# A change to a kernel

A Trainium2 kernel in Tile for eight cores. Each change is traced through the code before it is run; then its result is given, and at the end why.

## The inputs

From the reference program:

~~~python
D_MODEL = 1024
BATCH = 1
SEQ = 2048
DEPTH = 1
SSM_WIDTH = 512
SSM_GROUP = 16
SSM_GROUPS = SSM_WIDTH // SSM_GROUP
SSM_STATE = 64
ATT_HEADS = 8
ATT_HEAD_DIM = 64
ATT_WIDTH = ATT_HEADS * ATT_HEAD_DIM
KV_LATENT = 128
IDX_HEADS = 4
IDX_HEAD_DIM = 64
TOPK_MAX = 256
Q_BLOCK = 128
FFN_HIDDEN = ((-(-8 * D_MODEL // 3) + 255) // 256) * 256
IN_SIZES = (SSM_WIDTH, ATT_WIDTH, KV_LATENT, IDX_HEADS * IDX_HEAD_DIM, IDX_HEAD_DIM, IDX_HEADS, D_MODEL, D_MODEL)
D_IN = sum(IN_SIZES)
EPS = 1e-6
kernel_name = "hybrid_s5_dsa_swiglu_adaln"
~~~

The reference program's inputs, by name, type and shape, before any split over the cores:

~~~text
x: bfloat16 [1, 2048, 1024]
c: bfloat16 [1, 1024]
w_mod: bfloat16 [1, 1024, 6144]
b_mod: bfloat16 [1, 6144]
norm1_g: bfloat16 [1, 1024]
w_in: bfloat16 [1, 1024, 3524]
ssm_a_re: bfloat16 [1, 32, 64]
ssm_a_im: bfloat16 [1, 32, 64]
ssm_log_dt: bfloat16 [1, 32]
ssm_b_re: bfloat16 [1, 32, 64, 16]
ssm_b_im: bfloat16 [1, 32, 64, 16]
ssm_c_re: bfloat16 [1, 32, 16, 64]
ssm_c_im: bfloat16 [1, 32, 16, 64]
ssm_d: bfloat16 [1, 512]
w_ssm_glu: bfloat16 [1, 512, 2048]
b_ssm_glu: bfloat16 [1, 2048]
kv_norm_g: bfloat16 [1, 128]
idx_k_norm_g: bfloat16 [1, 64]
w_uk: bfloat16 [1, 128, 8, 64]
w_uv: bfloat16 [1, 128, 8, 64]
w_attn_proj: bfloat16 [1, 512, 1024]
w_out: bfloat16 [1, 1024, 1024]
norm2_g: bfloat16 [1, 1024]
w_ffn_gate: bfloat16 [1, 1024, 2816]
w_ffn_up: bfloat16 [1, 1024, 2816]
w_ffn_down: bfloat16 [1, 2816, 1024]
final_g: bfloat16 [1024]
~~~

## The kernel

This version passes the check below. Parts that the changes do not touch are left out, as marked.

~~~python
import math
import numpy as np
import concourse.bass as bass
from concourse import mybir
from concourse.replica_groups import PhysicalAddress, get_dma_mask_from_physical, logical_to_physical_core_id
F32 = mybir.dt.float32
BF16 = mybir.dt.bfloat16
F16 = mybir.dt.float16
ACT = mybir.ActivationFunctionType
OP = mybir.AluOpType
AX = mybir.AxisListType
CORES = ("core_a", "core_b", "hbm")
GROUPS = [list(range(8))]
EPS = 1e-6
NEG = -1.0e30
MAGIC = 12582912.0
TWO_PI = 2.0 * math.pi
D, HID, TOPK = 1024, 2816, 256
C_XS, C_Q, C_IX, C_GA = 0, 512, 1024, 1476
N_IX = 452
SPAN = 2.0 ** 13
DELTA = SPAN * 2.0 ** -31
QS = 256.0
NEG_S = -3.0 * SPAN
NIT = 16
NST = 8
NITA = 15
RING = 6
NPRE = 4
def input_shard_spec():
    return {
        "w_mod": (None, None, CORES),
        "b_mod": (None, CORES),
    }
def kernel(tc, ins, outs):
    nc = tc.nc
    out = outs[0]
    vec, act, pool, pe, sp = nc.vector, nc.scalar, nc.gpsimd, nc.tensor, nc.sync
    import contextlib
    st = contextlib.ExitStack()
    with st:
        cst = st.enter_context(tc.sbuf_pool(name="cst", bufs=1))
        sml = st.enter_context(tc.sbuf_pool(name="sml", bufs=2))
        wk = st.enter_context(tc.sbuf_pool(name="wk", bufs=2))
        big = st.enter_context(tc.sbuf_pool(name="big", bufs=1))
        ring = st.enter_context(tc.sbuf_pool(name="ring", bufs=1))
        phase = contextlib.ExitStack()
        st.enter_context(phase)
        def newpool(name):
            phase.close()
            return phase.enter_context(tc.sbuf_pool(name=name, bufs=1, reuse_waits="tile"))
# ... lines 52 to 54 left out
        def T(shape, dt, name, p=cst, **kw):
            return p.tile(list(shape), dt, name=name, **kw)
        def mmps(name="mm"):
            return ps.tile([128, 512], F32, name=name, tag="mm")
        def allgather(dst, src, stream=None):
            with tc.collective(replica_groups=GROUPS, shared_outs=[dst], sems=1, stream=stream) as cc:
                (r,) = cc.sems
                n = len(src.shape) - 1
                f = " ".join("abcd"[:n])
                inc = cc.remote_dma_broadcast_einops(dst, src, remote_sem=r, repeat=f"R p {f} -> S p R {f}")
                cc.wait_inc(r, inc, acquire=[dst])
        def alltoall(dst, src, stream=None):
            with tc.collective(replica_groups=GROUPS, shared_outs=[dst], sems=1, stream=stream) as cc:
                (r,) = cc.sems
                inc = cc.remote_dma_broadcast_einops(
                    dst, src, remote_sem=r, rearrange="R (S c) f -> S (R c) f", sizes={"S": 8, "R": 8})
                cc.wait_inc(r, inc, acquire=[dst])
        ET = mybir.EngineType
# ... lines 73 to 87 left out
        def wview(name, c0=None, c1=None):
            v = ins[name][0]
            if c0 is not None:
                v = v[:, c0:c1]
            return v.rearrange("(k p) n -> p k n", p=128)
# ... lines 93 to 95 left out
        pool.memset(idf[:], 0.0)
        pool.affine_select(out=idf[:], in_=idf[:], compare_op=OP.not_equal, fill=1.0, base=0,
                           pattern=[[-1, 128]], channel_multiplier=1)
        mhalf = T([128, 8], F32, "mhalf")
# ... lines 100 to 109 left out
        def bcast(ap_1d, n, name):
            t = T([128, n], BF16, name)
            pool.dma_start(t[:], ap_1d.unsqueeze(0).broadcast_to([128, n]))
            return t
# ... lines 114 to 123 left out
        def rsqrt_pool(dst, src, w):
            pool.tensor_tensor(out=dst, in0=src, in1=mhalf[:, 0:w], op=OP.pow)
        tp = ps.tile([128, 512], BF16, name="tp", tag="mm")
# ... lines 127 to 130 left out
        vec.tensor_copy(cond2[:, :, 0], condf[:])
        vec.tensor_tensor(out=cond2[:, :, 1], in0=condf[:], in1=cond2[:, :, 0], op=OP.subtract)
        accA = T([128, 8, 128], F32, "accA", big)
        accB = T([128, 8, 256], F32, "accB", big, tag="accB")
# ... lines 135 to 140 left out
            vec.tensor_scalar(dst[:], ddB[:, :, 0:n], off, -DELTA, op0=OP.add, op1=OP.mult)
            vec.tensor_tensor(out=acc[:], in0=acc[:], in1=dst[:], op=OP.add)
        actc = T([128, 3], F32, "actc")
        vec.memset(actc[:, 2:3], -MAGIC)
        vec.memset(actc[:, 0:1], 0.25)
        vec.memset(actc[:, 1:2], MAGIC)
        cuts = (2.0 * TOPK - 1024 - 1.5, TOPK - 0.5)
        edges = (-7.5 * DELTA, 2048.5 * DELTA)
        nedge = T([128, 2], F32, "nedge")
        ncut = T([128, 1], F32, "ncut")
        cut4, edge4 = T([128, 4], F32, "cut4"), T([128, 4], F32, "edge4")
        for e in range(2):
            vec.memset(edge4[:, 2 * e:2 * e + 2], edges[e])
            for t in range(2):
                vec.memset(cut4[:, 2 * e + t:2 * e + t + 1], cuts[t])
        vec.memset(ncut[:], -cuts[0])
        for e in range(2):
            vec.memset(nedge[:, e:e + 1], -edges[e])
        pms = []
        for kh in range(2):
            pm = pl.tile([128, 1024], F32, name="pm", tag="pb")
            for i in range(6):
                for k in range(4 * kh, 4 * kh + 4):
                    pe.matmul(pm[:, 2 * i:2 * i + 2], lhsT=wmod[:, k, 128 * i:128 * i + 128], rhs=cond2[:, k, :],
                              start=(k % 4 == 0), stop=(k % 4 == 3))
            pms.append(pm[:, 0:12].rearrange("p (i t) -> p i t", t=2))
        tp2 = ps.tile([128, 512], BF16, name="tp2", tag="mm")
# ... lines 168 to 174 left out
        vec.tensor_tensor(out=m6[:, 1], in0=m6[:, 0], in1=pms[1], op=OP.add)
        vec.tensor_tensor(out=mod6[:], in0=m6[:, 1, :, 0], in1=pvec[:, 24:30], op=OP.add)
        vec.tensor_tensor(out=mod6[:], in0=mod6[:], in1=m6[:, 1, :, 1], op=OP.add)
# ... lines 178 to 189 left out
        def wtile(name, shape, view, after=None):
            t = T(shape, BF16, name, ring, tag="w", bufs=RING)
            if after is not None:
                vec.tensor_copy(t[:, 0, 0:1], after)
            sp.dma_start(t[:], view)
            return t
        pidg = pool.partition_id()
        def mine(name, pat):
            v = ins[name][0].rearrange("(g s) " + pat + " -> s g " + pat, s=8)
            return v[bass.ds(pidg, 1)].rearrange("o g " + pat + " -> (o g) " + pat)
# ... lines 200 to 222 left out
        vec.scalar_tensor_tensor(out=a1[:], in0=scale1, scalar=1.0, in1=pvec[:, 8:16], op0=OP.add, op1=OP.mult)
        gkm = T([128, 1], F32, "gkm")
        vec.tensor_reduce(out=gkm[:], in_=gk[:], axis=AX.X, op=OP.max, apply_absolute_value=True)
        uh = T([128, 8, 256], BF16, "uh", big)
        ul = T([128, 8, 256], BF16, "ul", er)
        pts_ = [pl.tile([128, 1024], F32, name="pix", tag="pb") for _ in range(2)]
        trs = {}
        def xtrans(k):
            tx = mmps("tx")
            for k2 in range(2):
                for t in range(2):
                    pe.transpose(tx[:, 256 * k2 + 128 * t:256 * k2 + 128 * t + 128], xn[:, t, 128 * (k + k2):128 * (k + k2) + 128], idf[:])
                trs[k + k2] = tx[:, 256 * k2:256 * k2 + 256]
        def proj(k):
            for t in range(2):
                for i, u in enumerate((uh, ul)):
                    pe.matmul(pts_[t][:, 0:N_IX], lhsT=u[:, k, 128 * t:128 * t + 128], rhs=wix[:, k, :],
                              start=(k == 0 and i == 0), stop=(k == 7 and i == 1))
# ... lines 241 to 257 left out
        svt = ps.tile([128, 512], BF16, name="svt", tag="mm")
# ... lines 259 to 261 left out
        def xs_proj(gp, g2):
            if g2 == 0:
                pxs.append(mmps("px"))
            g = 2 * gp + g2
            for k in range(8):
                pe.matmul(pxs[gp][:, 256 * g2:256 * g2 + 256], lhsT=wxs[:, k, 128 * g:128 * g + 128], rhs=uh[:, k, :], start=(k == 0), stop=(k == 7))
        def xs_copy(gp):
            act.copy(xst[:, 2 * gp:2 * gp + 2, :].rearrange("p a b -> p (a b)"), pxs[gp][:])
# ... lines 270 to 286 left out
        def inv_norm(t):
            vec.tensor_scalar(s8[:, t], s8[:, t], 1e-30, None, op0=OP.add)
            rsqrt_pool(r8[:, t], s8[:, t], 4)
        kth = ps.tile([128, 1024], F16, name="kth", tag="mm")
# ... lines 291 to 299 left out
        KT = T([128, 8, 256], F16, "KT", big, tag="KT")
# ... lines 301 to 304 left out
        cth = ps.tile([128, 1024], F16, name="cth", tag="mm")
# ... lines 306 to 319 left out
        def q_ops(t):
# ... lines 321 to 325 left out
            def tr(src, dst):
                th = ps.tile([128, 512], F16, name="thq", tag="mm")
                for h in range(4):
                    pe.transpose(th[:, 128 * h:128 * h + 128], src[:, h].rearrange("p a b -> p (a b)"), idh[:])
                return lambda: act.copy(dst[:, :, 128 * t:128 * t + 128], th[:].rearrange("p (h q) -> p h q", h=4))
# ... lines 331 to 347 left out
        vec.tensor_tensor(out=wa[:], in0=s8[:], in1=r8[:], op=OP.mult)
# ... lines 349 to 353 left out
        vec.tensor_reduce(out=wsum[:], in_=wa[:], axis=AX.X, op=OP.add, apply_absolute_value=True)
# ... lines 355 to 365 left out
        vec.scalar_tensor_tensor(out=a2[:], in0=scale2, scalar=1.0, in1=pvec[:, 16:24], op0=OP.add, op1=OP.mult)
# ... lines 367 to 376 left out
        def low_edge():
            vec.tensor_scalar(wn[:], wrow[:], 0.0, None, op0=OP.min)
            vec.tensor_reduce(out=lo[:], in_=wn[:], axis=AX.X, op=OP.add)
            vec.tensor_scalar(lo[:], lo[:], gkm[:, 0:1], 8.02 * QS, op0=OP.mult, op1=OP.mult)
            vec.tensor_scalar(L0[:], lo[:], -(2.0 ** -10) * SPAN, None, op0=OP.add)
            vec.tensor_scalar(H0[:], lo[:], (1.0 - 2.0 ** -10) * SPAN, None, op0=OP.add)
        md = newpool("md")
        def pt_(name, shape=(128, 4)):
            return T(list(shape), F32, name, md)
        def ptt(o, a, b, op):
            pool.tensor_tensor(out=o, in0=a, in1=b, op=op)
        def pts(o, a, s1, s2, o1, o2=None):
            if o2 is None:
                pool.tensor_scalar(o, a, s1, None, op0=o1)
            else:
                pool.tensor_scalar(o, a, s1, s2, op0=o1, op1=o2)
        are, aim = svec[:, 0:4], svec[:, 4:8]
# ... lines 394 to 413 left out
        NP = 9
# ... lines 415 to 419 left out
        def outer(o, v, w):
            ptt(o, v.unsqueeze(1).broadcast_to([128, 4, NP]), w.unsqueeze(2).broadcast_to([128, 4, NP]), OP.mult)
# ... lines 422 to 443 left out
        tiles = ((accA, 128, 1024), (accB, 256, 2048))
# ... lines 445 to 460 left out
        def tables():
            act.activation(mg[:], mg[:], ACT.Exp)
            act.activation(trg[:].rearrange("p a g n -> p (a g n)"), angf, ACT.Sin, scale=TWO_PI)
            act.activation(lb[:], lba[:], ACT.Sin, scale=TWO_PI)
# ... lines 465 to 467 left out
        def ctab(i):
            tcp = ps.tile([128, 512], BF16, name="tcp", tag="mm")
            pe.transpose(tcp[:, 0:64], crow[:, i].rearrange("p a b -> p (a b)"), idb[0:64, 0:64])
            act.copy(crt[:, i].rearrange("p g c -> p (g c)"), tcp[:, 0:64])
            act.mul(crn[:, i].rearrange("p g c -> p (g c)"), tcp[:, 0:64], -1.0)
# ... lines 473 to 492 left out
        jkA = T([128, 1024], BF16, "jkA", md, tag="rl", bufs=3)
        def tiny(name, w=1):
            return T([128, w], F32, name, sml, tag=name, bufs=2)
        def countA(neg_thr, c):
            act.activation(jkA[:], accs[0], ACT.Sign, bias=neg_thr, accum_out=c)
        cs2 = T([128, 2, 2], F32, "cs2", sml)
# ... lines 499 to 526 left out
        ptt(tq[:], lm1[:], aim, OP.mult)
        ptt(cim[:], cim[:], tq[:], OP.subtract)
        ptt(cim[:], cim[:], den[:], OP.mult)
        def bc16(a):
            return a.unsqueeze(2).broadcast_to([128, 4, 16])
# ... lines 532 to 535 left out
        ptt(tb[:], bi[:], bc16(cim[:]), OP.mult)
        ptt(bbr[:], bbr[:], tb[:], OP.subtract)
        ptt(bbi[:], bi[:], bc16(cre[:]), OP.mult)
        ptt(tb[:], br[:], bc16(cim[:]), OP.mult)
        ptt(bbi[:], bbi[:], tb[:], OP.add)
        WET = T([128, 4, 8, 16], BF16, "WET", md)
        WSWT = T([128, 4, 8, 16], BF16, "WSWT", md)
        WY = T([128, 4, 9, 16], BF16, "WY", md)
        WY2 = T([128, 4, 9, 16], BF16, "WY2", md)
        def pair(dst, n, terms, op):
            os_ = []
            for q, (kd, coef) in enumerate(terms):
                o = T([128, 4, 9, 16], F32, f"pr{q}", md, tag=f"pr{q}")
                ptt(o[:, :, 0:n, :], coef.unsqueeze(2).broadcast_to([128, 4, n, 16]),
                    trg[:, kd, :, 0:n].unsqueeze(3).broadcast_to([128, 4, n, 16]), OP.mult)
                os_.append(o[:, :, 0:n, :])
            ptt(dst[:], os_[0], os_[1], op)
        pair(WET, 8, ((0, bbr[:]), (1, bbi[:])), OP.subtract)
        X = T([128, 4, 256], BF16, "X", big, tag="X")
        alltoall(X[:].rearrange("p g j -> p (g j)"), xst[:].rearrange("p g j -> p (g j)"))
        pair(WSWT, 8, ((1, bbr[:]), (0, bbi[:])), OP.add)
        for hf in (0, 1):
            ptt(lng[:, hf], lng[:, hf], lnrs[hf][:], OP.subtract)
        pair(WY, 9, ((2, crt[:, 0]), (3, crt[:, 1])), OP.subtract)
        def f_cst():
            act.activation(cst_t[:], lng[:], ACT.Sin, scale=TWO_PI)
        CTt, STt = cst_t[:, 0], cst_t[:, 1]
        wide = T([128, 2048], F32, "wide", md)
        w16 = wide[:].bitcast(F16)
        y16, j16 = w16[:, 0:2048], w16[:, 2048:4096]
        def countB(thr, c):
            vec.tensor_scalar(j16, y16, thr, None, op0=OP.is_ge, op1=OP.add, accum_out=c)
        wukT = T([128, 4, 128], BF16, "wukT", md, tag="dgd")
        qT = T([128, 4, 256], F16, "qT", md, tag="zc")
        qlat = T([128, 8, 256], F16, "qlat", big)
        qlv = qlat[:].rearrange("p (a b) j -> p a b j", b=2)
        def f_wuk():
            tw = ps.tile([128, 512], BF16, name="tw", tag="mm")
            for hp in range(4):
                pe.transpose(tw[:, 128 * hp:128 * hp + 128], wuk[:, 128 * hp:128 * hp + 128], idb[:])
            act.copy(wukT[:].rearrange("p a b -> p (a b)"), tw[:])
        def f_q(gp):
            pq = mmps("pq")
            for g2 in range(2):
                hp = 2 * gp + g2
                for k in range(8):
                    pe.matmul(pq[:, 256 * g2:256 * g2 + 256], lhsT=wq[:, k, 128 * hp:128 * hp + 128], rhs=uh[:, k, :],
                              start=(k == 0), stop=(k == 7))
            act.copy(qT[:, 2 * gp:2 * gp + 2, :].rearrange("p a b -> p (a b)"), pq[:])
        def f_ql(h2, hh):
            pa = mmps("pqa")
            for i in range(2):
                hp = 2 * hh + i
                pe.matmul(pa[:, 256 * i:256 * i + 256], lhsT=wukT[64 * h2:64 * h2 + 64, hp, :],
                          rhs=qT[64 * h2:64 * h2 + 64, hp, :], start=True, stop=True)
            act.mul(qlv[:, 2 * hh:2 * hh + 2, h2, :], pa[:].rearrange("p (a j) -> p a j", a=2), 0.125)
        sga = T([128, 8, 256], BF16, "sga", big, tag="qhl")
        sgb = T([128, 8, 256], BF16, "sgb", big)
        def f_gate(i, fp):
            dst = (sga, sgb)[i // 2]
            pg = mmps("pg")
            for f2 in range(2):
                for k in range(8):
                    c0 = 128 * (2 * fp + f2)
                    pe.matmul(pg[:, 256 * f2:256 * f2 + 256], lhsT=wg[i][:, k, c0:c0 + 128], rhs=uh[:, k, :],
                              start=(k == 0), stop=(k == 7))
            f0 = 4 * (i % 2) + 2 * fp
            act.activation(dst[:, f0:f0 + 2, :].rearrange("p a b -> p (a b)"), pg[:], ACT.Sigmoid)
        gbc = T([128, 3, D], BF16, "gbc", big)
        mrow = T([24, 128], BF16, "mrow")
        def f_row():
            tpm = ps.tile([128, 512], BF16, name="tpm", tag="mm")
            pe.transpose(tpm[0:24, 0:128], m24[:], idb[:])
            act.copy(mrow[:], tpm[0:24, 0:128])
            scr = nc.dram_tensor("gate_rows", [3, D], BF16).ap()
            sp.dma_start(scr.rearrange("i (k p) -> (i k) p", p=128), mrow[:])
            sp.dma_start(gbc[:], scr.unsqueeze(0).broadcast_to([128, 3, D]))
        wes = {}
        def f_we(src, nm):
            dst = T([128, 4, 128], BF16, nm, md, tag="wsw" if nm == "WSW" else nm)
            wes[nm] = dst
            tt_ = ps.tile([128, 512], BF16, name="tt_", tag="mm")
            for g in range(4):
                pe.transpose(tt_[:, 128 * g:128 * g + 128], src[:, g].rearrange("p l c -> p (l c)"), idb[:])
            act.copy(dst[:].rearrange("p g m -> p (g m)"), tt_[:])
        ss = {}
        WT = T([128, 4, 128], BF16, "WT", md)
        def f_toep():
            fpad = T([128, 4, 240], BF16, "fpad", md)
            ypad = T([128, 4, 256], BF16, "ypad", md)
            ss["pads"] = (fpad, ypad)
            pair(WY2, 9, ((3, crn[:, 0]), (2, crn[:, 1])), OP.add)
            pool.memset(fpad[:], 0.0)
            pool.memset(ypad[:], 0.0)
            ss["dgd"] = dgd = T([128, 4, 128], BF16, "dgd", md, tag="dgd")
            for g in range(4):
                pts(dgd[:, g, :], idf[:], svec[:, 8 + g:9 + g], None, OP.mult)
            pool.tensor_copy(fpad[:, :, 112:128], WET[:, :, 7, :])
            pool.tensor_copy(ypad[:, :, 128:256], WY[:, :, 0:8, :].rearrange("p g l c -> p g (l c)"))
        def f_ptz():
            (fpad, ypad), dgd = ss["pads"], ss["dgd"]
            ptz = pl.tile([128, 1024], F32, name="ptz", tag="pb")
            for g in range(4):
                for l in range(8):
                    pe.matmul(ptz[:, 128 * g:128 * g + 128], lhsT=fpad[:, g, 112 - 16 * l:240 - 16 * l],
                              rhs=ypad[:, g, 128 - 16 * l:256 - 16 * l], start=(l == 0), stop=False)
                pe.matmul(ptz[:, 128 * g:128 * g + 128], lhsT=idb[:], rhs=dgd[:, g, :], start=False, stop=True)
            act.copy(WT[:].rearrange("p g m -> p (g m)"), ptz[:, 0:512])
        def f_ep(gp):
            if gp == 0:
                ss["Ep"] = T([128, 4, 256], F32, "Ep", md, tag="Ep")
                ss["Zs"] = T([128, 4, 256], F32, "Zs", md, tag="lnr")
                pool.memset(ss["Zs"][:, :, 0:1], 0.0)
            pe1, pe2 = mmps("pe1"), mmps("pe2")
            for g2 in range(2):
                g = 2 * gp + g2
                pe.matmul(pe1[:, 256 * g2:256 * g2 + 256], lhsT=wes["WE"][:, g, :], rhs=X[:, g, :], start=True, stop=True)
                pe.matmul(pe2[:, 256 * g2:256 * g2 + 256], lhsT=wes["WSW"][:, g, :], rhs=X[:, g, :], start=True, stop=True)
            sl = slice(2 * gp, 2 * gp + 2)
            t1 = T([128, 512], F32, "t1", md, tag="rl", bufs=3)
            ev = ss["Ep"][:, sl].rearrange("p a b -> p (a b)")
            vec.tensor_tensor(out=ev, in0=pe1[:], in1=CTt[:, sl].rearrange("p a b -> p (a b)"), op=OP.mult)
            vec.tensor_tensor(out=t1[:], in0=pe2[:], in1=STt[:, sl].rearrange("p a b -> p (a b)"), op=OP.mult)
            ptt(ev, ev, t1[:], OP.add)
        def f_zs(gp):
            Ep, Zs = ss["Ep"], ss["Zs"]
            for g in (2 * gp, 2 * gp + 1):
                vec.tensor_tensor_scan(out=Zs[:, g, 1:256], data0=m8[:, g:g + 1].broadcast_to([128, 255]), data1=Ep[:, g, 0:255],
                                       initial=0.0, op0=OP.mult, op1=OP.add)
            if gp == 0:
                ss["zc"] = T([128, 4, 256], BF16, "zc", md, tag="zc")
                ss["zsn"] = T([128, 4, 256], BF16, "zsn", md, tag="zsn")
                pool.memset(ss["zc"][:, :, 0:1], 0.0)
                pool.memset(ss["zsn"][:, :, 0:1], 0.0)
# ... lines 670 to 672 left out
        gy = T([128, 4, 256], BF16, "gy", big, tag="xst")
        def f_y(gp):
            py = mmps("py")
            for g2 in range(2):
                g = 2 * gp + g2
                o = py[:, 256 * g2:256 * g2 + 256]
                pe.matmul(o, lhsT=WT[:, g, :], rhs=X[:, g, :], start=True, stop=False)
                pe.matmul(o, lhsT=WY[:, g, 1:9, :].rearrange("p l c -> p (l c)"), rhs=ss["zc"][:, g, :], start=False, stop=False)
                pe.matmul(o, lhsT=WY2[:, g, 1:9, :].rearrange("p l c -> p (l c)"), rhs=ss["zsn"][:, g, :], start=False, stop=True)
            act.activation(gy[:, 2 * gp:2 * gp + 2, :].rearrange("p a b -> p (a b)"), py[:], ACT.Gelu_apprx_tanh)
        from functools import partial as P_
        fill = {0: [f_row, f_wuk, P_(f_q, 0)], 1: [P_(f_q, 1)], 2: [P_(f_we, WET, "WE"), P_(f_ql, 0, 0)],
                3: [P_(f_we, WSWT, "WSW"), P_(f_ql, 0, 1)], 4: [f_cst], 5: [P_(f_ql, 1, 0)], 6: [P_(f_ql, 1, 1), f_toep],
                7: [P_(f_ep, 0)], 8: [P_(f_ep, 1), P_(f_gate, 0, 0)], 9: [P_(f_gate, 0, 1)], 10: [P_(f_zs, 0), P_(f_gate, 1, 0)],
                11: [P_(f_zs, 1), P_(f_gate, 1, 1)], 12: [P_(f_gate, 2, 0), P_(f_gate, 2, 1)],
                13: [f_ptz, P_(f_gate, 3, 0)], 14: [P_(f_gate, 3, 1), P_(f_y, 0)], 15: [P_(f_y, 1)]}
        nw = T([128, NIT + 1], F32, "nw", sml, bufs=1)
        ttA = tiny("ttA")
        vec.tensor_copy(y16, accs[1])
        for e in range(2):
            countB(edges[e], cs2[:, e, 1:2])
        ge, mlo, mhi = (tiny(nm, 4) for nm in ("ge", "mlo", "mhi"))
        lo2, hi2, wd2 = (tiny(nm, 2) for nm in ("lo2", "hi2", "wd2"))
        csf = cs2[:].rearrange("p e t -> p (e t)")
        vec.tensor_tensor(out=ge[:], in0=csf, in1=cut4[:], op=OP.is_ge)
        vec.tensor_scalar(mlo[:], ge[:], -1.0, -NEG, op0=OP.add, op1=OP.mult)
        vec.tensor_scalar(mhi[:], ge[:], -NEG, None, op0=OP.mult)
        vec.tensor_tensor(out=mlo[:], in0=mlo[:], in1=edge4[:], op=OP.add)
        vec.tensor_tensor(out=mhi[:], in0=mhi[:], in1=edge4[:], op=OP.add)
        vec.tensor_tensor(out=lo2[:], in0=mlo[:, 0:2], in1=mlo[:, 2:4], op=OP.max)
        vec.tensor_tensor(out=hi2[:], in0=mhi[:, 0:2], in1=mhi[:, 2:4], op=OP.min)
        vec.tensor_tensor(out=lo2[:], in0=lo2[:], in1=L0[:], op=OP.max)
        vec.tensor_tensor(out=hi2[:], in0=hi2[:], in1=H0[:], op=OP.min)
        vec.tensor_tensor(out=wd2[:], in0=hi2[:], in1=lo2[:], op=OP.subtract)
        wts = [T([128, NIT + 1], F32, f"wt{t}", sml, bufs=1) for t in range(2)]
        for t in (1, 0):
            vec.tensor_scalar(wts[t][:], pw2[:], wd2[:, t:t + 1], 0.5, op0=OP.mult, op1=OP.mult)
        wt1 = wts[1]
        tt1 = tiny("ttB")
        vec.tensor_tensor(out=tt1[:], in0=lo2[:, 1:2], in1=wt1[:, 0:1], op=OP.add)
        vec.tensor_scalar(nw[:], wts[0][:], -1.0, None, op0=OP.mult)
        vec.tensor_scalar(ttA[:], lo2[:, 0:1], -1.0, nw[:, 0:1], op0=OP.mult, op1=OP.add)
        loB = None
        state = [[ttA, wts[0], None], [tt1[:], wt1]]
        itA = [0]
        def stepA():
            i = itA[0]
            itA[0] += 1
            nt = state[0][0]
            c = tiny("cA")
            countA(nt[:, 0:1], c[:])
            sg_ = tiny("sgA")
            act.activation(sg_[:], c[:], ACT.Sign, bias=ncut[:, 0:1])
            state[0][2] = sg_
            if i + 1 < NITA:
                n2 = tiny("ntA")
                act.activation(n2[:], sg_[:], ACT.Identity, scale=nw[:, i + 1:i + 2], bias=nt[:, 0:1])
                state[0][0] = n2
        for i in range(NIT):
            tt, wt = state[1]
            ib = i % NST
            ix = ib if ib == NST - 1 else ib + 1
            c = tiny("cB")
            countB(tt, c[:])
            dl = tiny("dlB")
            vec.tensor_scalar(dl[:], c[:], cuts[1], wt[:, ib:ib + 1], op0=OP.is_ge, op1=OP.mult)
            tn = tiny("ttB")
            vec.scalar_tensor_tensor(out=tn[:], in0=dl[:], scalar=wt[:, ix:ix + 1], in1=tt, op0=OP.subtract, op1=OP.add)
            state[1][0] = tn[:]
            if ib == NST - 1:
                th_ = tiny("thB")
                vec.tensor_scalar(th_[:], tn[:], wt[:, ib:ib + 1], None, op0=OP.add)
                if loB is None:
                    ta = tiny("taB")
                    vec.scalar_tensor_tensor(out=ta[:], in0=tn[:], scalar=-1.0, in1=th_[:], op0=OP.mult, op1=OP.max)
                    th_ = ta
                fz = tiny("fzB")
                vec.tensor_scalar(fz[:], th_[:], 2.0 ** -10, 2.0 ** -23, op0=OP.mult, op1=OP.add)
                l2 = tiny("l2B")
                if loB is None:
                    vec.tensor_tensor(out=l2[:], in0=tn[:], in1=fz[:], op=OP.subtract)
                else:
                    vec.scalar_tensor_tensor(out=l2[:], in0=tn[:], scalar=fz[:, 0:1], in1=loB, op0=OP.subtract, op1=OP.add)
                w2 = tiny("w2B")
                vec.scalar_tensor_tensor(out=w2[:], in0=fz[:], scalar=2.0, in1=wt[:, ib:ib + 1], op0=OP.mult, op1=OP.add)
                if i + 1 < NIT:
                    wt = T([128, NIT + 1], F32, "wtB", sml, bufs=1)
                    vec.tensor_scalar(wt[:], pw2[:], w2[:, 0:1], 0.5, op0=OP.mult, op1=OP.mult)
                    loB = l2[:]
                    vec.tensor_scalar(y16, accs[1], loB, None, op0=OP.subtract)
                    state[1] = [wt[:, 0:1], wt]
                else:
                    state[1] = [l2, w2]
            if i < NITA - 2:
                stepA()
            for fn in fill.get(i, ()):
                fn()
        mbA = T([128, 1024], BF16, "mbA", big)
        mbB = T([128, 2048], BF16, "mbB", big)
        mbs = (mbA, mbB)
        def finish(t):
            tot = 1024 * (t + 1)
            if t == 0:
                sgh = tiny("sgh")
                vec.tensor_scalar(sgh[:], state[0][2][:], -1.0, 0.5, op0=OP.add, op1=OP.mult)
                loA = tiny("loA")
                vec.scalar_tensor_tensor(out=loA[:], in0=sgh[:], scalar=state[0][1][:, NITA - 1:NITA], in1=state[0][0][:],
                                         op0=OP.mult, op1=OP.subtract)
                state[0] = [loA, state[0][1][:, NITA - 1:NITA]]
            lo, wd_ = state[t]
            nhi = tiny(f"nhi{t}")
            vec.tensor_scalar(nhi[:], lo[:], -1.0, wd_[:, 0:1], op0=OP.mult, op1=OP.subtract)
            hi = tiny(f"hi{t}")
            vec.tensor_tensor(out=hi[:], in0=lo[:], in1=wd_[:, 0:1], op=OP.add)
            low = tiny(f"low{t}")
            vec.scalar_tensor_tensor(out=low[:], in0=wd_[:, 0:1], scalar=-0.5, in1=lo[:], op0=OP.mult, op1=OP.add)
            c = tiny(f"ch{t}", t + 1)
            def counts():
                jk = jkA if t == 1 else T([128, 1024], BF16, "jkC", at, tag="hn", bufs=2)
                for i in range(t + 1):
                    act.activation(jk[:], accs[t][:, 1024 * i:1024 * i + 1024], ACT.Sign, bias=nhi[:, 0:1], accum_out=c[:, i:i + 1])
            if t == 1:
                counts()
            eng = (pool, vec)[t]
            y = wide if t == 1 else T([128, 1024], F32, "yA", big, tag="KT")
            eng.tensor_scalar(y[:], accs[t], hi[:, 0:1], NEG, op0=OP.is_ge, op1=OP.mult)
            eng.tensor_tensor(out=y[:], in0=y[:], in1=accs[t], op=OP.add)
            yield
            if t == 0:
                counts()
                yield
            v9 = tiny(f"v9{t}", 9)
            vec.memset(v9[:, 8:9], NEG)
            vec.max(out=v9[:, 0:8], in_=y[:])
            yield
            rk = tiny(f"rk{t}")
            vec.tensor_scalar(rk[:], c[:, 0:1], -1.0, 2.0 * TOPK - 2.5 - tot, op0=OP.mult, op1=OP.add)
            if t == 1:
                vec.tensor_tensor(out=rk[:], in0=rk[:], in1=c[:, 1:2], op=OP.subtract)
            vec.tensor_scalar(rk[:], rk[:], 16.0, None, op0=OP.min)
            yield
            oh = tiny(f"oh{t}", 9)
            vec.tensor_scalar(oh[:], idx9[:], rk[:, 0:1], None, op0=OP.subtract)
            yield
            vec.tensor_tensor(out=oh[:], in0=oh[:], in1=oh[:], op=OP.mult)
            yield
            vec.scalar_tensor_tensor(out=oh[:], in0=oh[:], scalar=1.0, in1=v9[:], op0=OP.is_lt, op1=OP.mult)
            yield
            thr = tiny(f"thr{t}")
            vec.tensor_reduce(out=thr[:], in_=oh[:], axis=AX.X, op=OP.add)
            yield
            vec.tensor_tensor(out=thr[:], in0=thr[:], in1=low[:], op=OP.max)
            vec.tensor_scalar(mbs[t][:], accs[t], thr[:, 0:1], NEG, op0=OP.is_lt, op1=OP.mult)
        warm = tiny("warm")
        act.activation(warm[:], mhalf[:, 0:1], ACT.Exp)
        finB = finish(1)
        next(finB)
        wglu = [wtile(f"wglu{i}", [128, 2, 2048], wview("w_ssm_glu")[:, 2 * i:2 * i + 2, :]) for i in range(2)]
        wap = wtile("wap", [128, 4, 1024], wview("w_attn_proj"))
        wo = [wtile(f"wo{i}", [128, 4, 1024], wview("w_out")[:, 4 * i:4 * i + 4, :]) for i in range(2)]
        GY = T([128, 4, 256], BF16, "GY", big, tag="X")
        alltoall(GY[:].rearrange("p g j -> p (g j)"), gy[:].rearrange("p g j -> p (g j)"))
        yss = T([128, 8, 256], BF16, "yss", big)
        hb = T([128, 8], F32, "hb")
        pool.tensor_scalar(hb[:], pvec[:, 38:46], 0.5, None, op0=OP.mult)
        def glu(f):
            pv = mmps("pv")
            for half in range(2):
                for g in range(4):
                    c0 = 1024 * half + 128 * f
                    pe.matmul(pv[:, 256 * half:256 * half + 256], lhsT=wglu[g // 2][:, g % 2, c0:c0 + 128], rhs=GY[:, g, :],
                              start=(g == 0), stop=(g == 3))
            sg = T([128, 256], F32, "sg", wk, tag="w", bufs=11)
            act.activation(sg[:], pv[:, 256:512], ACT.Tanh, scale=0.5, bias=hb[:, f:f + 1])
            sv = T([128, 256], F32, "sv", wk, tag="w", bufs=11)
            act.activation(sv[:], pv[:, 0:256], ACT.Identity, bias=pvec[:, 30 + f:31 + f])
            svs[f] = (sg, sv)
        svs = {}
        def glu_gate(f):
            sg, sv = svs.pop(f)
            pool.tensor_scalar(sg[:], sg[:], 0.5, 0.5, op0=OP.mult, op1=OP.add)
            pool.tensor_tensor(out=sv[:], in0=sg[:], in1=sv[:], op=OP.mult)
            pool.tensor_tensor(out=yss[:, f, :], in0=sv[:], in1=sga[:, f, :], op=OP.mult)
        def logits_half(n, hf):
            t, h = heads[n]
            w = (128, 256)[t]
            rsl = 512 // w
            pb = pl.tile([128, 1024], F32, name="pb", tag="pb")
            for q2 in range(2):
                r0 = (hf * 2 + q2) * rsl
                pe.matmul(pb[:, 512 * q2:512 * q2 + 512], lhsT=qlat[:, h, 128 * t:128 * t + 128],
                          rhs=cT[:, r0:r0 + rsl, 0:w], start=True, stop=True)
            hs[n].setdefault("pb", []).append(pb)
        heads = [(t, h) for t in (1, 0) for h in range(8)]
        hs = [{} for _ in heads]
        logits_half(0, 0)
        logits_half(0, 1)
        stepA()
        stepA()
        while itA[0] < NITA:
            stepA()
        for f in range(4):
            glu(f)
            glu_gate(f)
        for _ in finB:
            pass
        finA = finish(0)
        next(finA)
        for f in range(4, 8):
            glu(f)
        at = newpool("at")
        attT = T([128, 4, 256], BF16, "attT", big)
        pairs, oTs = {}, {}
        def a_mask(n):
            t, h = heads[n]
            ng = T([128, 2048], F32, "ng", at, tag="ng", bufs=2)
            m0 = -NEG
            for hf, pb in enumerate(hs[n]["pb"]):
                m1 = T([128, 1], F32, "m1", sml, tag="m1", bufs=6)
                vec.tensor_tensor_reduce(out=ng[:, 1024 * hf:1024 * hf + 1024], in0=pb[:], in1=mbs[t][:, 1024 * hf:1024 * hf + 1024],
                                         scale=-1.0, scalar=m0, op0=OP.add, op1=OP.min, accum_out=m1[:])
                m0 = m1[:, 0:1]
            hs[n].update(ng=ng, m=m0)
        def a_exp(n):
            t, h = heads[n]
            tot = 1024 * (t + 1)
            if n % 2 == 0:
                pairs[n // 2] = dict(Z=T([128, 2], F32, "Z", sml, tag="Z", bufs=3), PT=T([128, 16, 2, 128], F16, "PT", at, tag="PT", bufs=2))
            P = T([128, 2048], F16, "P", at, tag="P", bufs=2)
            act.activation(P[:, 0:tot], hs[n]["ng"][:, 0:tot], ACT.Exp, scale=-1.0, bias=hs[n]["m"],
                           accum_out=pairs[n // 2]["Z"][:, n % 2:n % 2 + 1])
            hs[n]["P"] = P
        def a_trans(n):
            t, h = heads[n]
            hs[n]["tr"] = []
            for k8 in range(t + 1):
                tr = ps.tile([128, 8, 128], F16, name="tr", tag="mm")
                for j in range(8):
                    pe.transpose(tr[:, j, :], hs[n]["P"][:, 1024 * k8 + 128 * j:1024 * k8 + 128 * j + 128], idh[:])
                hs[n]["tr"].append(tr)
        def a_evict(n):
            t, h = heads[n]
            for k8, tr in enumerate(hs[n]["tr"]):
                o = pairs[n // 2]["PT"][:, 8 * k8:8 * k8 + 8, n % 2, :]
                if (k8 if t == 1 else n % 2) == 0:
                    vec.tensor_copy(o, tr[:])
                else:
                    act.copy(o, tr[:])
        def a_sums(p):
            z = pairs[p]
            vec.reciprocal(z["Z"][:], z["Z"][:])
            dgz = T([128, 2, 128], F16, "dgz", sml)
            for i in range(2):
                pool.tensor_scalar(dgz[:, i, :], idh[:], z["Z"][:, i:i + 1], None, op0=OP.mult)
            z["dgz"] = dgz
        def a_bcast(p):
            z = pairs[p]
            z["pz"] = pz = mmps("pz")
            pe.matmul(pz[:, 0:256], lhsT=ones_h[:], rhs=z["dgz"][:].rearrange("p h q -> p (h q)"), start=True, stop=True)
            z["zb"] = T([128, 256], F32, "zb", at, tag="zb", bufs=2)
        def a_zcopy(p):
            z = pairs[p]
            act.copy(z["zb"][:], z["pz"][:, 0:256])
        def a_values(p):
            t = heads[2 * p][0]
            z = pairs[p]
            nkt = 8 * (t + 1)
            z["po"] = po = mmps("po")
            for kt in range(nkt):
                cw = cN[:, kt, 0, :] if t == 0 else cN[:, kt // 2, kt % 2, :]
                pe.matmul(po[:, 0:256], lhsT=cw, rhs=z["PT"][:, kt].rearrange("p h q -> p (h q)"), start=(kt == 0), stop=(kt == nkt - 1))
        def a_scale(p):
            t = heads[2 * p][0]
            z = pairs[p]
            if t not in oTs:
                oTs[t] = T([128, 8, 128], F16, "oT", at, tag="oT", bufs=2)
            zb = z["zb"]
            h0 = heads[2 * p][1]
            vec.tensor_tensor(out=oTs[t][:, h0:h0 + 2, :].rearrange("p h q -> p (h q)"), in0=z["po"][:, 0:256], in1=zb[:], op=OP.mult)
        def a_out(t):
            pu = mmps("pu")
            for h in range(8):
                pe.matmul(pu[64 * (h % 2):64 * (h % 2) + 64, 128 * (h // 2):128 * (h // 2) + 128],
                          lhsT=wuv[:, 64 * h:64 * h + 64], rhs=oTs[t][:, h, :], start=True, stop=True)
            act.copy(attT[:, :, 128 * t:128 * t + 128], pu[:].rearrange("p (a q) -> p a q", a=4))
# ... lines 958 to 960 left out
        def u2(k, c0, c1):
            return u2s[k // 4][:, k % 4, c0:c1]
        ms = {}
        def f32tmp():
            return T([128, 1024], F32, "tg", at, tag="tg")
        def m_pp(t):
            ms["pp"] = pp = pl.tile([128, 1024], F32, name="pp", tag="pb")
            for f in range(8):
                for k in range(4):
                    pe.matmul(pp[:, 128 * f:128 * f + 128], lhsT=wap[:, k, 128 * f:128 * f + 128], rhs=attT[:, k, 128 * t:128 * t + 128],
                              start=(k == 0), stop=(k == 3))
        def m_mix(t, parts, eng):
            tmp = f32tmp()
            n = 8 // parts
            for i in range(parts):
                fs = slice(n * i, n * i + n)
                ts_ = slice(128 * t, 128 * t + 128)
                v = tmp[:].rearrange("p (f q) -> p f q", f=8)[:, fs]
                vec.tensor_tensor(out=v, in0=ms["pp"][:].rearrange("p (f q) -> p f q", f=8)[:, fs], in1=sgb[:, fs, ts_], op=OP.mult)
                eng.tensor_tensor(out=mg_[:, fs, ts_], in0=v, in1=yss[:, fs, ts_], op=OP.add)
        def m_wo(t, c0, c1):
            pw = ms[f"pw{c0}"] = pl.tile([128, 1024], F32, name="pw", tag="pb")
            for k in range(8):
                pe.matmul(pw[:, 0:c1 - c0], lhsT=mg_[:, k, 128 * t:128 * t + 128],
                          rhs=wo[k // 4][:, k % 4, c0:c1], start=(k == 0), stop=(k == 7))
        def m_res(t, c0, c1):
            if c0 == 0:
                ms["tg"] = f32tmp()
                ms["v"] = T([128, 2], F32, "r2v", sml, tag=f"r2v{t}")
            cs = slice(c0, c1)
            vec.tensor_tensor(out=ms["tg"][:, cs], in0=ms[f"pw{c0}"][:, 0:c1 - c0], in1=gbc[:, 0, cs], op=OP.mult)
            vec.tensor_tensor(out=h[:, t, cs], in0=ms["tg"][:, cs], in1=x_sb[:, t, cs], op=OP.add)
        def m_sq(t, q, c0, c1):
            sqh = T([128, 768], BF16, "sqh", at, tag="sqh")
            act.activation(sqh[:, 0:c1 - c0], h[:, t, c0:c1], ACT.Square, scale=D ** -0.5, accum_out=ms["v"][:, q:q + 1])
        def m_norm(t):
            v = ms["v"]
            vec.tensor_scalar(v[:, 0:1], v[:, 0:1], v[:, 1:2], EPS, op0=OP.add, op1=OP.add)
            r = T([128, 1], F32, "r2", sml, tag=f"r2r{t}")
            rsqrt_pool(r[:], v[:, 0:1], 1)
            hn = T([128, D], BF16, "hn", at, tag="hn", bufs=2)
            vec.tensor_scalar(hn[:], h[:, t, :], r[:, 0:1], None, op0=OP.mult)
            ms["hn"] = hn
        def m_u2t(t):
            ms["tu"] = []
            for a in range(2):
                tu = ps.tile([128, 512], BF16, name="tu", tag="mm")
                for k in range(4):
                    pe.transpose(tu[:, 128 * k:128 * k + 128], ms["hn"][:, 512 * a + 128 * k:512 * a + 128 * k + 128], idb[:])
                ms["tu"].append(tu)
        def m_u2e(t):
            for k in range(8):
                o, i_ = u2(k, 128 * t, 128 * t + 128), ms["tu"][k // 4][:, 128 * (k % 4):128 * (k % 4) + 128]
                if k >= 4:
                    act.activation(o, i_, ACT.Identity, scale=a2[:, k:k + 1], bias=shift2[:, k:k + 1])
                else:
                    vec.tensor_scalar(o, i_, a2[:, k:k + 1], shift2[:, k:k + 1], op0=OP.mult, op1=OP.add)
        def gup(ch):
            w = T([128, 2, 8, 256], BF16, "wgu", ring, tag="w", bufs=RING)
            sp.dma_start(w[:, 0], wgv[:, :, 256 * ch:256 * ch + 256])
            sp.dma_start(w[:, 1], wuv_[:, :, 256 * ch:256 * ch + 256])
            return w
        wgu = []
        def pe_late(s):
            if s == 12:
                m_pp(1)
            elif s in (15, 17):
                m_wo(1, 256 * (s - 15), 256 * (s - 15) + 512)
        def dve_late(s):
            if s == 13:
                m_mix(1, 1, pool)
            elif s in (16, 17):
                m_res(1, 512 * (s - 16), 512 * (s - 16) + 512)
            elif s == 18:
                m_norm(1)
        def act_late(s):
            if s in (16, 17):
                m_sq(1, s - 16, 512 * (s - 16), 512 * (s - 16) + 512)
        for s in range(20):
            p = s // 2 - 2 if s % 2 == 0 and 4 <= s < 20 else None
            if s == 12:
                a_out(1)
# ... lines 1043 to 1046 left out
            if s == 1:
                next(finA)
            if 2 <= s <= 17:
                a_trans(s - 2)
            if p is not None:
                a_bcast(p)
            if s + 1 < 16:
                logits_half(s + 1, 0)
            if p is not None:
                a_values(p)
            if s + 1 < 8:
                logits_half(s + 1, 1)
            pe_late(s)
            if p is not None:
                a_zcopy(p)
            if s % 2 == 1 and 5 <= s:
                a_scale((s - 5) // 2)
            if s % 2 == 1 and 3 <= s <= 17:
                a_sums((s - 3) // 2)
            if 3 <= s <= 6:
                glu_gate(s + 1)
            if 4 <= s <= 7:
                for _ in range((1, 2, 2, 2)[s - 4]):
                    next(finA, None)
            if 2 <= s <= 17:
                a_evict(s - 2)
# ... lines 1073 to 1077 left out
        def ffn1(i):
            pf = mmps("pf")
            for q in range(2):
                for k in range(8):
                    pe.matmul(pf[:, 128 * q:128 * q + 128], lhsT=wgu[i // 2][:, q, k, 128 * (i % 2):128 * (i % 2) + 128],
                              rhs=u2(k, 128, 256), start=(k == 0), stop=(k == 7))
            sl_ = T([128, 256], F32, "sl_", wk, tag="w", bufs=11)
            act.activation(sl_[:, 0:128], pf[:, 0:128], ACT.Silu)
            act.copy(sl_[:, 128:256], pf[:, 128:256])
            pool.tensor_tensor(out=hid1[:, i, :], in0=sl_[:, 0:128], in1=sl_[:, 128:256], op=OP.mult)
# ... lines 1088 to 1170 left out
        def phys(arm, r):
            return logical_to_physical_core_id(arm.logical - arm.logical % 8 + r, arm.node_id_4)
# ... lines 1173 to 1195 left out
~~~

## The check

Each version is built for the chip and then run in the instruction-level simulator with its race detector on. The run must end, and the outputs must be finite and agree with the reference within bounds. A version can fail by a data race, a semaphore race, a deadlock, NaN or inf, wrong values, a read of memory that it has not written, or a refusal by the build. The simulator fills memory that was never written with NaN and refuses most reads of bytes that still belong to an earlier tile. Tile gives a tile its slot at its first write; tiles of one tag take their slots in the order in which the code first writes them, while other ready work may be reordered; a deadlock over slots is found when the kernel is built.

## Change 1, to the kernel above

~~~diff
--- before.py
+++ after.py
@@ -27,6 +27,7 @@
 NITA = 15
 RING = 6
 NPRE = 4
+NO_A = (4, 5, 14)
 def input_shard_spec():
     return {
         "w_mod": (None, None, CORES),
@@ -147,13 +148,11 @@
         cuts = (2.0 * TOPK - 1024 - 1.5, TOPK - 0.5)
         edges = (-7.5 * DELTA, 2048.5 * DELTA)
         nedge = T([128, 2], F32, "nedge")
-        ncut = T([128, 1], F32, "ncut")
         cut4, edge4 = T([128, 4], F32, "cut4"), T([128, 4], F32, "edge4")
         for e in range(2):
             vec.memset(edge4[:, 2 * e:2 * e + 2], edges[e])
             for t in range(2):
                 vec.memset(cut4[:, 2 * e + t:2 * e + t + 1], cuts[t])
-        vec.memset(ncut[:], -cuts[0])
         for e in range(2):
             vec.memset(nedge[:, e:e + 1], -edges[e])
         pms = []
@@ -681,12 +680,11 @@
                 pe.matmul(o, lhsT=WY2[:, g, 1:9, :].rearrange("p l c -> p (l c)"), rhs=ss["zsn"][:, g, :], start=False, stop=True)
             act.activation(gy[:, 2 * gp:2 * gp + 2, :].rearrange("p a b -> p (a b)"), py[:], ACT.Gelu_apprx_tanh)
         from functools import partial as P_
-        fill = {0: [f_row, f_wuk, P_(f_q, 0)], 1: [P_(f_q, 1)], 2: [P_(f_we, WET, "WE"), P_(f_ql, 0, 0)],
-                3: [P_(f_we, WSWT, "WSW"), P_(f_ql, 0, 1)], 4: [f_cst], 5: [P_(f_ql, 1, 0)], 6: [P_(f_ql, 1, 1), f_toep],
-                7: [P_(f_ep, 0)], 8: [P_(f_ep, 1), P_(f_gate, 0, 0)], 9: [P_(f_gate, 0, 1)], 10: [P_(f_zs, 0), P_(f_gate, 1, 0)],
-                11: [P_(f_zs, 1), P_(f_gate, 1, 1)], 12: [P_(f_gate, 2, 0), P_(f_gate, 2, 1)],
-                13: [f_ptz, P_(f_gate, 3, 0)], 14: [P_(f_gate, 3, 1), P_(f_y, 0)], 15: [P_(f_y, 1)]}
-        nw = T([128, NIT + 1], F32, "nw", sml, bufs=1)
+        fill = {0: [f_row, f_wuk], 1: [P_(f_we, WET, "WE")], 2: [P_(f_we, WSWT, "WSW")], 3: [P_(f_q, 0)], 4: [f_cst, P_(f_q, 1)],
+                5: [P_(f_gate, 0, 0)], 6: [P_(f_gate, 0, 1), f_toep], 7: [P_(f_ep, 0), P_(f_gate, 1, 0), P_(f_gate, 1, 1)],
+                8: [P_(f_ep, 1), P_(f_gate, 2, 0)], 9: [P_(f_gate, 2, 1)], 10: [P_(f_zs, 0), P_(f_gate, 3, 0), P_(f_ql, 1, 0)],
+                11: [P_(f_zs, 1), P_(f_gate, 3, 1), P_(f_ql, 1, 1)], 12: [P_(f_ql, 0, 0)],
+                13: [f_ptz, P_(f_ql, 0, 1)], 14: [P_(f_y, 0)], 15: [P_(f_y, 1)]}
         ttA = tiny("ttA")
         vec.tensor_copy(y16, accs[1])
         for e in range(2):
@@ -710,35 +708,43 @@
         wt1 = wts[1]
         tt1 = tiny("ttB")
         vec.tensor_tensor(out=tt1[:], in0=lo2[:, 1:2], in1=wt1[:, 0:1], op=OP.add)
-        vec.tensor_scalar(nw[:], wts[0][:], -1.0, None, op0=OP.mult)
-        vec.tensor_scalar(ttA[:], lo2[:, 0:1], -1.0, nw[:, 0:1], op0=OP.mult, op1=OP.add)
+        vec.tensor_scalar(ttA[:], lo2[:, 0:1], -1.0, wts[0][:, 0:1], op0=OP.mult, op1=OP.subtract)
         loB = None
         state = [[ttA, wts[0], None], [tt1[:], wt1]]
         itA = [0]
-        def stepA():
-            i = itA[0]
+        def stepA_count():
+            state[0][2] = tiny("cA")
+            countA(state[0][0][:, 0:1], state[0][2][:])
+        def stepA_less():
+            wt = state[0][1]
+            dl = tiny("dlA")
+            vec.tensor_scalar(dl[:], state[0][2][:], cuts[0], wt[:, itA[0]:itA[0] + 1], op0=OP.is_lt, op1=OP.mult)
+            state[0][2] = dl
             itA[0] += 1
-            nt = state[0][0]
-            c = tiny("cA")
-            countA(nt[:, 0:1], c[:])
-            sg_ = tiny("sgA")
-            act.activation(sg_[:], c[:], ACT.Sign, bias=ncut[:, 0:1])
-            state[0][2] = sg_
-            if i + 1 < NITA:
-                n2 = tiny("ntA")
-                act.activation(n2[:], sg_[:], ACT.Identity, scale=nw[:, i + 1:i + 2], bias=nt[:, 0:1])
-                state[0][0] = n2
+        def stepA_move():
+            if itA[0] < NITA:
+                nt = tiny("ntA")
+                vec.scalar_tensor_tensor(out=nt[:], in0=state[0][2][:], scalar=state[0][1][:, itA[0]:itA[0] + 1], in1=state[0][0][:],
+                                         op0=OP.subtract, op1=OP.add)
+                state[0][0] = nt
         for i in range(NIT):
             tt, wt = state[1]
             ib = i % NST
             ix = ib if ib == NST - 1 else ib + 1
             c = tiny("cB")
             countB(tt, c[:])
+            stepping = i not in NO_A and itA[0] < NITA
+            if stepping:
+                stepA_count()
             dl = tiny("dlB")
             vec.tensor_scalar(dl[:], c[:], cuts[1], wt[:, ib:ib + 1], op0=OP.is_ge, op1=OP.mult)
+            if stepping:
+                stepA_less()
             tn = tiny("ttB")
             vec.scalar_tensor_tensor(out=tn[:], in0=dl[:], scalar=wt[:, ix:ix + 1], in1=tt, op0=OP.subtract, op1=OP.add)
             state[1][0] = tn[:]
+            if stepping:
+                stepA_move()
             if ib == NST - 1:
                 th_ = tiny("thB")
                 vec.tensor_scalar(th_[:], tn[:], wt[:, ib:ib + 1], None, op0=OP.add)
@@ -763,8 +769,6 @@
                     state[1] = [wt[:, 0:1], wt]
                 else:
                     state[1] = [l2, w2]
-            if i < NITA - 2:
-                stepA()
             for fn in fill.get(i, ()):
                 fn()
         mbA = T([128, 1024], BF16, "mbA", big)
@@ -773,11 +777,8 @@
         def finish(t):
             tot = 1024 * (t + 1)
             if t == 0:
-                sgh = tiny("sgh")
-                vec.tensor_scalar(sgh[:], state[0][2][:], -1.0, 0.5, op0=OP.add, op1=OP.mult)
                 loA = tiny("loA")
-                vec.scalar_tensor_tensor(out=loA[:], in0=sgh[:], scalar=state[0][1][:, NITA - 1:NITA], in1=state[0][0][:],
-                                         op0=OP.mult, op1=OP.subtract)
+                vec.scalar_tensor_tensor(out=loA[:], in0=state[0][0][:], scalar=-1.0, in1=state[0][2][:], op0=OP.mult, op1=OP.subtract)
                 state[0] = [loA, state[0][1][:, NITA - 1:NITA]]
             lo, wd_ = state[t]
             nhi = tiny(f"nhi{t}")
@@ -796,6 +797,8 @@
             eng = (pool, vec)[t]
             y = wide if t == 1 else T([128, 1024], F32, "yA", big, tag="KT")
             eng.tensor_scalar(y[:], accs[t], hi[:, 0:1], NEG, op0=OP.is_ge, op1=OP.mult)
+            if t == 1:
+                yield
             eng.tensor_tensor(out=y[:], in0=y[:], in1=accs[t], op=OP.add)
             yield
             if t == 0:
@@ -823,10 +826,18 @@
             yield
             vec.tensor_tensor(out=thr[:], in0=thr[:], in1=low[:], op=OP.max)
             vec.tensor_scalar(mbs[t][:], accs[t], thr[:, 0:1], NEG, op0=OP.is_lt, op1=OP.mult)
+        stepA_count()
+        finB = finish(1)
+        next(finB)
         warm = tiny("warm")
         act.activation(warm[:], mhalf[:, 0:1], ACT.Exp)
-        finB = finish(1)
-        next(finB)
+        stepA_less()
+        stepA_move()
+        while itA[0] < NITA:
+            stepA_count()
+            next(finB)
+            stepA_less()
+            stepA_move()
         wglu = [wtile(f"wglu{i}", [128, 2, 2048], wview("w_ssm_glu")[:, 2 * i:2 * i + 2, :]) for i in range(2)]
         wap = wtile("wap", [128, 4, 1024], wview("w_attn_proj"))
         wo = [wtile(f"wo{i}", [128, 4, 1024], wview("w_out")[:, 4 * i:4 * i + 4, :]) for i in range(2)]
@@ -867,10 +878,6 @@
         hs = [{} for _ in heads]
         logits_half(0, 0)
         logits_half(0, 1)
-        stepA()
-        stepA()
-        while itA[0] < NITA:
-            stepA()
         for f in range(4):
             glu(f)
             glu_gate(f)
@@ -878,7 +885,7 @@
             pass
         finA = finish(0)
         next(finA)
-        for f in range(4, 8):
+        for f in (4, 5):
             glu(f)
         at = newpool("at")
         attT = T([128, 4, 256], BF16, "attT", big)
@@ -1056,6 +1063,9 @@
                 a_values(p)
             if s + 1 < 8:
                 logits_half(s + 1, 1)
+            if s == 0:
+                glu(6)
+                glu(7)
             pe_late(s)
             if p is not None:
                 a_zcopy(p)
~~~

### Trace

1. The hunks, in order.
- `NO_A = (4, 5, 14)` is a new Python constant.
- `ncut` (cst, 1 column) and its memset go.
- `fill` is reordered: `f_we` to 1 and 2, `f_q` to 3 and 4, gates to 5 to 11, `f_ql` to 10 to 13. This touches tags `zc`, `dgd`, `mm`, `WE`, `wsw`, `qhl` and ring `w`. `nw` goes.
- `ttA` is computed from `wts[0]`.
- `stepA` on ScalarE becomes `stepA_count` (ScalarE), `stepA_less` and `stepA_move` (VectorE). Tag `dlA` is new and `sgA` goes.
- The loop interleaves them. The old call goes.
- `finish(0)` forms `loA` from `nt` and `dl`; `sgh` goes.
- `finish(1)` gains a yield.
- `finB`, `warm` and the last A steps move.
- `glu(6)` and `glu(7)` move into `s == 0`.

2. Number of A steps. `NO_A` leaves i = 0 to 3, 6 to 13 and 15, that is 4 + 8 + 1 = 13, so `itA` is 13 after the loop. The lone `stepA_count(); ...; stepA_less(); stepA_move()` makes it 14. `while itA[0] < NITA` runs once and makes it 15. `NITA = 15`, so the count matches.

3. Arithmetic of one A step. `nt` is the negated threshold.
- Start: `lo2 * -1 - wts[0][:, 0:1]` gives -(lo + w0), the same value that `nw[:, 0:1]`, equal to -w0, gave.
- First step: `is_lt` against `cuts[0]` = -513.5, times w0, gives dl = w0 when too few lie above. `itA` becomes 1, and nt = (dl - w1) + nt. For c above the cut this is nt - w1; below, nt + w0 - w1 = nt + w1, provided w0 = 2·w1. The B update, `(dl - wt[ix]) + tt`, rests on that same halving of `pw2`.
- Step with `itA` = 6 on entry: w6 enters dl, w7 enters the move.
- Last: w14 enters dl, `itA` = 15, and no move follows. `loA = -nt - dl` is thr, or thr - w14 when the count is short. The old form was `sgh*w14 - nt` with `sgh` 0 or -1, which is equal.
- Sign sums are integers, so -513.5 is never met exactly. Columns reach 14 of 17.

4. Operand legality and small tiles. `tensor_scalar` with one immediate and one `[P,1]` pointer is also the form of the B `dl`. Every `scalar_tensor_tensor` input is an fp32 SBUF tile starting at partition 0, so the quadrant hazard in the Trainium skill's VectorE page does not arise. The scalar is written by `wts[t]` before first use. Is a RAW on consecutive VectorE instructions exposed? That page warns that program order alone leaves a fresh `[P,1]` stale, but here the semaphores come from the dependency tracker, and `cA`, `dlA` and `ntA` are ordinary tiles with visible accesses.
Two slots each suffice: `cA` is written then read by `less`; `ntA` has one old and one new alive; `dlA` is read by `move`, or by `loA` at the end, with no later allocation. `state[0]` holds `[nt, dl]` when `finish(0)` runs, then is replaced by two entries before `lo, wd_ = state[t]`.

5. Removed names. `nw`, `ncut`, `sgh` and `sgA` have no remaining printed reader. Space shrinks apart from `dlA`, which takes `sgA`'s place in size.

6. The generator. `finish(1)` first yields after the `is_ge` pass into `wide`, then after the add. The first `next(finB)` reaches the first; the one in the while reaches the second; `for _ in finB` runs the rest. `state[1] = [l2, w2]` exists since i = 15. `wide` aliases `y16` and `j16`, and the last `countB` is at i = 15, earlier in code. `counts()` and `stepA_count` share `jkA` as a discarded output on one engine, a tracked WAW. `finish(0)` has no added yield, so its `next(finA)` pattern stands.

7. `fill` data order. `f_we` at 1 and 2 reads `WET` and `WSWT`, whose `pair` calls are before the loop. `f_q` (3, 4) and gates (5 on) read ring tiles written before it; gates stay in order 0, 1, 2, 3 and after `wq`'s last read at 4, so no printed ring successor is put before its predecessor's reads. `f_cst` at 4 precedes `f_ep` at 7. `f_ql` at 10 to 13 follows `f_wuk` and both `f_q`, and all four land before `logits_half(0, 0)`.

8. Shared tags. Here the order really changes. `wukT` and `dgd` share tag `dgd`; `qT` and `zc` share tag `zc`; pool `md` has bufs=1. Before the change the last `f_ql` preceded `f_toep` at 6 and `f_zs(0)` at 10. Now `f_toep` at 6 writes `dgd`, and `f_zs(0)` at 10 memsets `zc`, ahead in code of `f_ql(0, 1)` at 13, which reads `wukT` and `qT`. Is the old data overwritten? A slot is given at first write and a tile's release depends on all its accessors, so `dgd` and `zc` wait for `f_ql(0, 1)`. No overwrite follows; the question becomes a cycle.

9. Does `f_ql(0, 1)` depend on `dgd` or `zc`? Its matmuls read `wukT` and `qT` and need an `mm` slot; its `act.mul` writes `qlat`. `mm` tiles first written before it: `tpm`, `tw`, two `tt_`, two `pq`, eight `pg`, two pairs `pe1`/`pe2`, three `pqa`. `pg` frees on a ScalarE Sigmoid into `sga` or `sgb`. `pe1`/`pe2` free on VectorE products into `Ep` and `t1`; `t1` has tag `rl` with three slots, one for `jkA` and two for the two `t1`, so nothing waits there. None reads `dgd` or `zc`.
`ptz` at 13 needs `dgd` but is in `pl` under tag `pb`, not `mm`. `py`, which needs `zc`, comes at 14, after `f_ql(0, 1)` in `mm` order.

10. Can an engine queue close the loop instead? If instructions were queued strictly in code order, PE would hold `f_ptz` (13), waiting for `dgd`, in front of `f_ql(0, 1)`, which frees `dgd`: a hang. The pass that places instructions allows other ready work past one with no slot, and `f_ql(0, 1)` has no dependency on `f_ptz`, so PE can take it first. The same holds for Pool: the `dgd` multiplies can sit aside while `fpad`, `ypad` and the `f_ep` adds go on. The omitted `f_zs` lines may write `zc` from another engine; those writes wait likewise, and `f_ql(0, 1)` needs nothing printed from them. The graph is acyclic; the residual risk is a builder that does not set the blocked writes aside.

11. `f_ql` on PE. `h2 = 1` uses partitions 64 to 127 and now runs before `h2 = 0`. Each call has its own `pqa` tile. The two matmuls within one tile share a row position and disjoint columns, and both are complete groups with `start=True, stop=True`. The Trainium skill's PSUM page says a second `first_mm` clears bits and not data, so the first half stays. Different row tiles do not share a live bank.

12. Late `glu`. `glu(6)` and `glu(7)` at s = 0 read ring `wglu`, `GY` and `hb`, none in the closed `md`. `glu_gate(4)` to `glu_gate(7)` run at s = 3 to 6, so every `svs` entry exists before its pop. Calls 4 to 7 hold 8 `wk` tiles of 11. A `gup` call might be among the omitted lines before them, and printed `glu` needs no later ring tile.

13. Weighing. Values, counts, generator stages and operands agree. The riskiest access is `f_ql(0, 1)` reading `qT` and `wukT` after their tag successors are coded. It closes on release by all accessors, with `f_ptz` in `pb` and `f_y` later in `mm`, so no cycle exists. The forecast is a pass; a slot deadlock at build would be the first failure if one came.

Verdict before the run: it passes the check (chance of passing: 70 in 100).

### Result

The version deadlocked.

~~~text
concourse.bass_interp.DeadlockException: Deadlock detected!
Tile dgd_1073 (needed by I-1074, InstTensorScalarPtr from kernel.py::389) is waiting for a slot of tag 'dgd' (without tag= or offset=, a tile's tag is its name) of pool 'md' (bufs=1); all of that tag's slots are held by wukT_858.
Tile wgu_2055 (needed by I-2056, InstDMACopy from kernel.py::1027) is waiting for a slot of tag 'w' of pool 'ring' (bufs=6); all of that tag's slots are held by wap_1445, wglu0_1441, wglu1_1443, wgu_2013, wo0_1447, wo1_1449.
If the tiles on a line above must be live at the same time, raise bufs= for their tag or give some of them another tag.
Core 0, ins I-1075, InstTensorScalarPtr from kernel.py::389 deadlocked waiting for instruction I-1074, InstTensorScalarPtr from kernel.py::389 to start in instruction I-1075
Core 0, ins I-1076, InstTensorScalarPtr from kernel.py::389 deadlocked waiting for instruction I-1075, InstTensorScalarPtr from kernel.py::389 to start in instruction I-1076
Core 0, ins I-1078, InstTensorCopy from kernel.py::632 deadlocked waiting for instruction I-1077, InstTensorScalarPtr from kernel.py::389 to start in instruction I-1078
Core 0, ins I-1079, InstTensorCopy from kernel.py::633 deadlocked waiting for instruction I-1078, InstTensorCopy from kernel.py::632 to start in instruction I-1079
Core 0, ins I-1107, InstMemset from kernel.py::647 deadlocked waiting for instruction I-1079, InstTensorCopy from kernel.py::633 to start in instruction I-1107
Core 0, ins I-1117, InstTensorTensor from kernel.py::386 deadlocked waiting for instruction I-1107, InstMemset from kernel.py::647 to start in instruction I-1117
Core 0, ins I-1175, InstTensorTensor from kernel.py::386 deadlocked waiting for instruction I-1117, InstTensorTensor from kernel.py::386 to start in instruction I-1175
Core 0, ins I-1236, InstTensorScalarPtr from kernel.py::662 deadlocked waiting for instruction I-1117, InstTensorTensor from kernel.py::386 to complete in instruction I-1236
[cut]
~~~

## Trying a fix

The message has tile `dgd_1073` waiting for the only `dgd` slot, held by `wukT_858`. I-1074, the first `pts` multiply of `f_toep` at 6, holds the Pool queue: the copies, `Zs` memset and `ptt` adds stand behind it, and scan I-1236 of `f_zs` waits for add I-1117. The cut part likely continues: VectorE stops, `stepA_count` gets no new `nt`, and PE, with `f_ptz` in front, never reaches `f_ql(0, 1)`, whose matmuls are the last readers of `wukT`. The `fill` lines moving `f_ql` to 10 to 13 set it off. The `wgu_2055` line likely only follows from the stall. A repair must order every `f_ql` before `f_toep`; that also precedes `f_zs(0)`, whose `zc` shares the slot of `qT`, the same slip. Own tags would cost space nobody printed.

~~~diff
--- before.py
+++ after.py
@@ -682,8 +682,9 @@
         from functools import partial as P_
         fill = {0: [f_row, f_wuk], 1: [P_(f_we, WET, "WE")], 2: [P_(f_we, WSWT, "WSW")], 3: [P_(f_q, 0)], 4: [f_cst, P_(f_q, 1)],
-                5: [P_(f_gate, 0, 0)], 6: [P_(f_gate, 0, 1), f_toep], 7: [P_(f_ep, 0), P_(f_gate, 1, 0), P_(f_gate, 1, 1)],
-                8: [P_(f_ep, 1), P_(f_gate, 2, 0)], 9: [P_(f_gate, 2, 1)], 10: [P_(f_zs, 0), P_(f_gate, 3, 0), P_(f_ql, 1, 0)],
-                11: [P_(f_zs, 1), P_(f_gate, 3, 1), P_(f_ql, 1, 1)], 12: [P_(f_ql, 0, 0)],
-                13: [f_ptz, P_(f_ql, 0, 1)], 14: [P_(f_y, 0)], 15: [P_(f_y, 1)]}
+                5: [P_(f_ql, 1, 0), P_(f_ql, 1, 1), P_(f_gate, 0, 0)], 6: [P_(f_ql, 0, 0), P_(f_ql, 0, 1), P_(f_gate, 0, 1), f_toep],
+                7: [P_(f_ep, 0), P_(f_gate, 1, 0), P_(f_gate, 1, 1)],
+                8: [P_(f_ep, 1), P_(f_gate, 2, 0)], 9: [P_(f_gate, 2, 1)], 10: [P_(f_zs, 0), P_(f_gate, 3, 0)],
+                11: [P_(f_zs, 1), P_(f_gate, 3, 1)],
+                13: [f_ptz], 14: [P_(f_y, 0)], 15: [P_(f_y, 1)]}
         ttA = tiny("ttA")
         vec.tensor_copy(y16, accs[1])
~~~

All four `f_ql` calls now stand after `f_wuk` and both `f_q` calls and before the first writes of `dgd` and `zc`, as in the passing kernel, so both tag successors wait only for earlier work. No tile or byte is added. The risk left is a fault that the stall hid: the `wgu_2055` slot with `glu(6)` and `glu(7)` at `s == 0`, or values from the new A steps. Both read as sound, so a pass is likelier. Chance of passing: 82 in 100.

The patched version passed the check.

The run confirms that putting all four `f_ql` calls before `f_toep` and `f_zs(0)` ends the deadlock, and the `wgu_2055` wait is gone with it; the patched version was not run on a chip. The patch cures the fault for the check. It gives up the late `f_ql` places, 10 to 13, and keeps the early gates and the new A steps. How the stall reaches the last `f_ql`, through ScalarE or through `f_ptz` ahead of it on PE, is not in the printed part of the message and is not proven. The sentence that a repair "must" order every `f_ql` before `f_toep` says too much: tags of their own were another way, if the space allows.

## Why change 1 failed

The rule that decides the case comes from the message: where an engine's order is fixed, as the message shows for Pool here, later work waits for the blocked instruction to start, even when, like the `Zs` memset, it does not use the missing slot. The kernel before the change was protected by its order in `fill`: `[P_(f_ql, 1, 1), f_toep]` at 6 put the last reader of `wukT` ahead of the first write of its tag successor.

On a chip. The build stops while the instructions are being ordered, so no program exists and nothing reaches a chip.

The trace in hindsight. Step 10 went wrong. It raised a hang, with `f_ptz` in front of `f_ql(0, 1)` on PE, and dismissed it: "The pass that places instructions allows other ready work past one with no slot". It also claimed that on Pool "the `f_ep` adds go on". That some ready work may be reordered was taken to mean that blocked work is always passed; the message shows Pool holding I-1107 and I-1117 behind I-1074.

The printed order was enough for alarm: `f_toep` at 6, the last `wukT` reader at 13, one slot, with `f_ep`, `f_zs` and `f_ptz` between them. Step 9 checked data and the `mm`, `rl` and `pb` slots, not what each engine had queued behind the blocked write. Step 10's "The graph is acyclic" and step 13's "no cycle exists" rest on these and are false. Step 4 has a slip without effect: `state[0]` holds three entries when `finish(0)` runs, `nt`, `wts[0]` and `dl`, not `[nt, dl]`.

Step 8 rightly listed a second hazard, `zc` first written in code at 10 while `qT` is read until 13; the patched version lacks it, because its last `f_ql` is at 6.

To carry over. When a change moves the readers of a tile whose slot a later tile of its tag must take over (with bufs=1, the next one), check that its last reader still comes in code before the successor's first write. If not, follow what stands behind that write on each engine, and do not count on the scheduler to pass it.
